# A change to a kernel

A Trainium2 kernel in raw Bass for eight cores. Each change is traced through the code before it is run; then its result is given, and at the end why.

## The inputs

From the reference program:

~~~python
D_MODEL = 1024
BATCH = 1
SEQ = 512
DEPTH = 1
N_MEM = 256
EPS = 1e-6
ATTN_HEADS = 8
ATTN_KV_HEADS = 2
ATTN_HEAD_DIM = 64
WINDOW = 128
ATTN_BLOCK = 128
REL_BUCKETS = 32
REL_MAX_DIST = 128
DN_HEADS = 8
DN_KEY_DIM = 64
DN_VALUE_DIM = 64
DN_CONV = 5
DN_CHUNK = 64
MEM_HEADS = 4
MEM_HEAD_DIM = 128
D_FF = 2816
FFN_CONV = 3
N_BRANCH = 3
ATTN_Q = ATTN_HEADS * ATTN_HEAD_DIM
ATTN_KV = ATTN_KV_HEADS * ATTN_HEAD_DIM
DN_QK = DN_HEADS * DN_KEY_DIM
DN_V = DN_HEADS * DN_VALUE_DIM
MEM_Q = MEM_HEADS * MEM_HEAD_DIM
IN_SPLITS = (ATTN_Q, ATTN_KV, ATTN_KV, DN_QK, DN_QK, DN_V, DN_V, 2 * DN_HEADS, 2 * DN_HEADS, MEM_Q, N_BRANCH * D_MODEL)
D_IN = sum(IN_SPLITS)
kernel_name = "hybrid_gated_swa_deltanet_memory_encoder"
_drawn_inputs = setup_inputs
def setup_inputs(seed: int = 0) -> dict:
    key = jax.random.key(seed)
    ks = jax.random.split(key, 26)
    f32 = jnp.float32
    L = DEPTH
    def nrm(k, shape, scale):
        return jax.random.normal(k, shape, f32) * scale
    def gain(k, shape):
        return 1.0 + 0.05 * jax.random.normal(k, shape, f32)
    dt = jnp.exp(jax.random.uniform(ks[9], (L, 2, DN_HEADS), f32, math.log(1e-3), math.log(1e-1)))
    return {
        "x": nrm(ks[0], (BATCH, SEQ, D_MODEL), 1.0),
        "mem": nrm(ks[1], (BATCH, N_MEM, D_MODEL), 1.0),
        "rel_bias_table": nrm(ks[2], (REL_BUCKETS, ATTN_HEADS), 0.5),
        "norm_mix_g": gain(ks[3], (L, D_MODEL)),
        "w_in": nrm(ks[4], (L, D_MODEL, D_IN), D_MODEL ** -0.5),
        "attn_q_norm_g": gain(ks[5], (L, ATTN_HEAD_DIM)),
        "attn_k_norm_g": gain(ks[6], (L, ATTN_HEAD_DIM)),
        "attn_sink": nrm(ks[7], (L, ATTN_HEADS), 1.0),
        "dn_conv_w": nrm(ks[8], (L, DN_CONV, 2 * DN_QK + DN_V), DN_CONV ** -0.5),
        "dn_a_log": jnp.log(jax.random.uniform(ks[10], (L, 2, DN_HEADS), f32, 1.0, 16.0)),
        "dn_dt_bias": dt + jnp.log(-jnp.expm1(-dt)),
        "dn_out_norm_g": gain(ks[11], (L, DN_VALUE_DIM)),
        "mem_norm_g": gain(ks[12], (L, D_MODEL)),
        "mem_w_kv": nrm(ks[13], (L, D_MODEL, 2 * MEM_Q), D_MODEL ** -0.5),
        "mem_q_norm_g": gain(ks[14], (L, MEM_HEAD_DIM)),
        "mem_k_norm_g": gain(ks[15], (L, MEM_HEAD_DIM)),
        "w_br_attn": nrm(ks[16], (L, ATTN_Q, D_MODEL), ATTN_Q ** -0.5),
        "w_br_dn": nrm(ks[17], (L, DN_V, D_MODEL), DN_V ** -0.5),
        "w_br_mem": nrm(ks[18], (L, MEM_Q, D_MODEL), MEM_Q ** -0.5),
        "w_out": nrm(ks[19], (L, D_MODEL, D_MODEL), D_MODEL ** -0.5),
        "norm_ffn_g": gain(ks[20], (L, D_MODEL)),
        "ffn_w_up": nrm(ks[21], (L, D_MODEL, 2 * D_FF), D_MODEL ** -0.5),
        "ffn_conv_w": nrm(ks[22], (L, FFN_CONV, 2 * D_FF), FFN_CONV ** -0.5),
        "ffn_conv_b": nrm(ks[23], (L, 2 * D_FF), 0.01),
        "ffn_w_down": nrm(ks[24], (L, D_FF, D_MODEL), D_FF ** -0.5),
    }
def setup_inputs(seed=0):
    import zlib
    import numpy as np
    out = dict(_drawn_inputs(seed))
    spreads = {}
    factors = {'attn_q_norm_g': 8.0,
     'attn_k_norm_g': 8.0,
     'attn_sink': 8.0,
     'dn_out_norm_g': 15.179,
     'mem_norm_g': 8.0,
     'mem_q_norm_g': 8.0,
     'mem_k_norm_g': 8.0,
     'ffn_conv_b': 30.087,
     'rel_bias_table': 8.0,
     'norm_ffn_g': 6.062}
    for name, (base, spread) in spreads.items():
        noise = np.random.default_rng([zlib.crc32(name.encode()), seed]).standard_normal(out[name].shape)
        drawn = base * np.exp(spread * noise) if base else spread * noise
        out[name] = __import__('jax').numpy.asarray(drawn.astype(out[name].dtype))
    for name, factor in factors.items():
        out[name] = (out[name] * factor).astype(out[name].dtype)
    return out
~~~

## The kernel

This version passes the check below. Parts that the changes do not touch are left out, as marked.

~~~python
import numpy as np
import concourse.bass as bass
from concourse import mybir
from contextlib import ExitStack
CORES = 8
D, SEQ, P = 1024, 512, 128
KT = D // P
N_MEM = 256
MT = N_MEM // P
D_FF = 2816
EPS = 1e-6
AH, AKV, AD = 8, 2, 64
WINDOW, BUCKETS, MAX_DIST = 128, 32, 128
DH, DK = 8, 64
TAPS, CHUNK = 5, 64
MH, MD = 4, 128
ATTN_Q, ATTN_KV, DN_W, MEM_Q = AH * AD, AKV * AD, DH * DK, MH * MD
C_AQ = 0
C_AKV = C_AQ + ATTN_Q
C_DN = C_AKV + 2 * ATTN_KV
C_DZ = C_DN + 3 * DN_W
C_BA = C_DZ + DN_W
C_MQ = C_BA + 4 * DH
C_GATE = C_MQ + MEM_Q
NEG = -1e30
HB = 4
LEVELS = 6
OWN = SEQ // CORES
T = OWN + 2
HALF = T // 2
HALO = TAPS // 2
PIECE = CHUNK + 2 * HALO
OTHERS = CORES - 1
OWN_W = T + 2 * HALO
XW = 548
BANK_W = XW // 2
CONV_W = BANK_W - 2 * HALO
XT = 5
OWN_COLS = OWN_W
DQ_W = HALF + CHUNK + 2 * HALO + 3
TILES = 5
CW = TILES * P
FREE_COL = CW - CHUNK
SLOTS = 6
KEYS = 2 * P + T
BIAS_N = KEYS + T
X_COL = [0] + [OWN_W + P * t for t in range(XT - 1)]
X_N = [OWN_W] + [P] * (XT - 2) + [XW - OWN_W - P * (XT - 2)]
# ... lines 49 to 54 stand in the diff
WHOLE_FROM, WHOLE_EVERY = 6, 4
def piece_column(j):
    return OWN_W + PIECE * (j - 1)
def places(core):
    ahead = [(OWN * j + 1, 1) for j in range(core + 1, CORES)]
    before = [(OWN * j - 1, 0) for j in range(core)]
    return ahead + before
def slot_tile(s):
    return 0 if s < 2 else s - 1
KEY_GROUPS = ((0, P), (P, T), (P + T, P))
CONST_COLS = {}
# ... lines 66 to 76 left out
    upto, after, incl, strict = [], [], [], []
    use = np.zeros((2, P, SLOTS))
    for s in range(SLOTS):
        back = direction[s][half][:, None] == 1
# ... lines 81 to 99 left out
    own = OWN * core - 1 + n
# ... lines 101 to 104 left out
    key = OWN * core - 1 - WINDOW + np.arange(KEYS)
# ... lines 106 to 129 left out
N_PARAM = PARAM_AT
def product_units(key):
# ... lines 132 to 143 stand in the diff
        return [("mem_w_kv", 2 * i, 2, [(512 * key[1], 512)]) for i in range(4)]
    if kind == "by":
# ... lines 146 to 150 left out
    if kind == "down":
        return [("ffn_w_down", i, 1, [(0, D)]) for i in range(FT)]
# ... lines 153 to 159 stand in the diff
POOL_SCALES = 3
SQUARES = 4
LANE_APART = 7
# ... lines 163 to 169 stand in the diff
    fine, n = pieces(*key), PARTS[key[0]] // 2
    return [fine[i:i + n] for i in range(0, len(fine), n)]
def flat(steps):
    return sum((s if isinstance(s, list) else [s] for s in steps), [])
# ... lines 174 to 179 left out
def lane_stages(slots, apart):
    each = [slot_stages(s) for s in slots]
    length = max(apart * k + len(st) for k, st in enumerate(each))
    return [sum((st[i - apart * k] for k, st in enumerate(each) if 0 <= i - apart * k < len(st)), []) for i in range(length)]
WEIGHTS = {"decs": 0.5, "dec": 0.9, "levw": 0.65, "levy": 1.25, "uw": 1.3, "mn": 1.4, "chain": 1.3, "scanv": 2, "scans": 2, "attn_s": 2.2, "mscore": 1.7,
# ... lines 185 to 206 stand in the diff
    others = halves("gate", 0, 0) + halves("gate", 0, 1) + halves("z")
    attention = [("mkT",), ("qT",), ("aT",), ("mqT",)] + [("bias_keys", i) for i in range(4)] + [("mscore",), ("attn_s", 0), ("attn_m", 0), ("attn_e", 0), ("mscale",), ("attn_d", 0),
# ... lines 209 to 216 left out
    fill = flat(fill)
    lane = lane_stages((2, 3, 4, 5, 0, 1), LANE_APART)
    first = next(i for i, stage in enumerate(lane) if ("mn", 5, 1) in stage) + 1
    for k, st in enumerate([("state0",)] + [("chain", k) for k in range(1, OTHERS)]):
# ... lines 221 to 225 left out
    for st in lane:
# ... lines 227 to 235 left out
    merge, first, second = halves("by", 2, 1), pieces("wout", 0), pieces("wout", 1)
# ... lines 237 to 246 left out
ORDER = walk_order()
G_FIRST, D_FIRST, U_FIRST, NTH, UNITS, LAST_USE, UNIT_DONE = {}, {}, {}, {}, [], [], []
# ... lines 249 to 251 left out
    D_FIRST[STEP] = D_AT
# ... lines 253 to 269 left out
    return sum(ends_unit(o) for o in ORDER[:ORDER.index(step)])
def ring_places(n, *more, units=range(len(UNITS))):
    queue, out, places_ = [(i, None, 0) for i in range(n)], {}, n
# ... lines 273 to 277 left out
        slot, before, nth = queue.pop(0)
# ... lines 279 to 288 left out
RAW_PLACE = ring_places(RAW_N, *zip(RAW_SINCE, RAW_MORE))
# ... lines 290 to 292 left out
for NUMBER, (_, BEFORE, _) in RAW_PLACE.items():
# ... lines 294 to 302 left out
for NUMBER, (_, BEFORE, _) in HI_PLACE.items():
# ... lines 304 to 314 left out
def encoder_layer(nc, W, out, stop=None):
    F, R = mybir.dt.float32, mybir.dt.float32r
    ALU, ACT, AX = mybir.AluOpType, mybir.ActivationFunctionType, mybir.AxisListType
    X = AX.X
    order = ORDER if stop is None else ORDER[:stop]
    n_units = sum(map(ends_unit, order))
    ctx = ExitStack()
    with ctx:
        base = (nc.sbuf_base + 31) // 32 * 32
        end = nc.sbuf_usable_end
        at_end = [0]
        def place(name, shape, offset, dt=F):
            size = int(np.prod(shape[1:])) * 4
            at_end[0] = (offset + size + 31) // 32 * 32
            assert base + offset + size <= end, (name, base + offset + size, end)
            return nc.alloc_sbuf_tensor_at(name, shape, dt, offset=base + offset)
        def after(name, shape, dt=F):
            return place(name, shape, at_end[0], dt)
        def signal(name):
            return ctx.enter_context(nc.semaphore(name))
# ... lines 335 to 340 left out
        hown_hi = after("hown_hi", [P, KT, OWN_COLS], R)
        hown_lo = after("hown_lo", [P, KT, OWN_COLS], R)
# ... lines 343 to 347 left out
        st_a = after("st_a", [P, 16])
        st_d = after("st_d", [P, TILES + 1, DH])
        st_m = after("st_m", [P, 16])
        st_o = after("st_o", [P, DH])
        st_s = after("st_s", [P, 8, 4])
        g_slot = after("g_slot", [P, SLOTS, DH])
        b_slot = after("b_slot", [P, SLOTS, DH])
# ... lines 355 to 360 stand in the diff
        x0 = at_end[0]
        key_squares = place("key_squares", [P, SQUARES, DN_W], late0)
        at_end[0] = x0
        dn_nat = after("dn_nat", [P, 2 * TILES + 1, DN_W])
        l0 = at_end[0]
# ... lines 366 to 368 left out
        xt = place("xt", [P, XT, D], x0)
        hT_hi = place("hT_hi", [P, KT, XW], l0, R)
# ... lines 371 to 382 stand in the diff
        ba = after("ba", [P, TILES, 32])
        sp = after("sp", [P, 2, TILES, 16])
        w_ba = after("w_ba", [P, KT, 4 * DH])
# ... lines 386 to 394 left out
        kk, ku = dec, dec
        nn = after("nn", [P, 4, HB, CHUNK])
# ... lines 397 to 408 stand in the diff
        o1 = after("o1", [P, 2, HB, CHUNK])
        zs = after("zs", [P, DN_W])
# ... lines 411 to 418 left out
        hkey_hi = after("hkey_hi", [P, KT, 2, P], R)
        hkey_lo = after("hkey_lo", [P, KT, 2, P], R)
# ... lines 421 to 428 left out
        y_hi = after("y_hi", [P, 3, 4, T], R)
        y_lo = after("y_lo", [P, 3, 4, T], R)
# ... lines 431 to 436 stand in the diff
        w_hi_more = after("w_hi_more", [P, HI_MORE[0], UNIT], R)
        assert at_end[0] <= room_end
        at_end[0] = here
# ... lines 440 to 444 left out
        xo = place("xo", [T, D], l0)
        g_ffn = after("g_ffn", [T, D])
# ... lines 447 to 460 stand in the diff
        bias_rows = nc.dram_tensor("bias_rows", (AH, BIAS_N), F)
        def const(name, rows=slice(0, P), cols=None):
            c0, n = CONST_COLS[name]
            lo, hi = (0, n) if cols is None else cols
            return cst[rows, c0 + lo:c0 + hi]
# ... lines 466 to 470 left out
        def param(name, i=0, n=1, rows=slice(0, P)):
            return par[rows, PARAM_COLS[name] + i:PARAM_COLS[name] + i + n]
        g_full, d_full = signal("g_full"), signal("d_full")
        g_free = [signal(f"g_free{i}") for i in range(G_N)]
        d_free = [signal(f"d_free{i}") for i in range(D_N)]
# ... lines 476 to 479 left out
        ident_in, gmix_in, params_in, consts_in, mem_in, gmem_in, ba_in, table_in, bias_out, bias_in, xo_in, gffn_in, stored = (signal(n) for n in (
            "ident_in", "gmix_in", "params_in", "consts_in", "mem_in", "gmem_in", "ba_in", "table_in", "bias_out", "bias_in", "xo_in", "gffn_in", "stored"))
        table_ready, ss_made, var_made, sqrt_made, x_scaled, m_scaled, part_hi, hown_made = (signal(n) for n in (
            "table_ready", "ss_made", "var_made", "sqrt_made", "x_scaled", "m_scaled", "part_hi", "hown_made"))
        hkey_made = signal("hkey_made")
        tap_made, dn_silu, ba_rounded, ba_split, sp_made, softplus_made, beta_made, slots_made = (signal(n) for n in (
            "tap_made", "dn_silu", "ba_rounded", "ba_split", "sp_made", "softplus_made", "beta_made", "slots_made"))
        dn_inverse, dn_scaled, a_scaled, mk_scaled, mq_scaled, bias_masked, keys_scaled, keys_squared = (signal(n) for n in (
# ... lines 488 to 493 stand in the diff
        ua_made, conv_made, silu_made, glu_made, y2_in, pads_zero, out_made = (signal(n) for n in (
            "ua_made", "conv_made", "silu_made", "glu_made", "y2_in", "pads_zero", "out_made"))
# ... lines 496 to 499 left out
        for st in ORDER:
# ... lines 501 to 503 left out
            elif st[0] in ("attn_o", "mout", "h2T"):
                HI_AT[st] = hi_count
# ... lines 506 to 511 stand in the diff
            return NTH[st]
        def f_level(s, hb, l):
# ... lines 514 to 541 left out
        def runs_of(src, first, step, n):
            v = src[:, first:first + CHUNK]
            return bass.AP(tensor=v.tensor, offset=v.offset, ap=[v.ap[0], [step, n], [1, CHUNK]])
        def compact(dst, first, n):
            return dst[:, P + CHUNK * (first - 1):P + CHUNK * (first - 1 + n)].rearrange("p (j n) -> p j n", j=n)
        def decay_of(kind, s, hb, rows=slice(0, P)):
# ... lines 548 to 550 left out
        def _(sync):
            ident = CONST_COLS["upto"][0]
            sync.dma_start(xt[:, 0, :], W["xs"][0]).then_inc(x_in[0], 16)
            sync.dma_start(g_mix[:], W["norm_mix_g"].to_broadcast([P, D])).then_inc(gmix_in, 16)
            sync.dma_start(cst[:, 0:ident], W["consts"][:, 0:ident]).then_inc(ident_in, 16)
            for t in range(1, XT):
                sync.dma_start(xt[:, t, :], W["xs"][t]).then_inc(x_in[t], 16)
            sync.dma_start(par[:], W["params"]).then_inc(params_in, 16)
            def load_unit(u):
                slot, before, _ = RAW_PLACE[u]
# ... lines 561 to 563 left out
                elif u in RAW_SINCE:
                    for f in area_fills(RAW_SINCE.index(u)):
                        sync.wait_ge(d_free[f % D_N], f // D_N + 1)
                sync.dma_start(raw_of(u), W["stream"][u]).then_inc(raw_loaded[slot], 16)
            done = min(RAW_N, n_units)
# ... lines 569 to 576 stand in the diff
                    sync.wait_ge(d_free[fx % D_N], fx // D_N + 1)
            sync.dma_start(mx[:], W["mem"].rearrange("(t p) d -> p t d", p=P)).then_inc(mem_in, 16)
            sync.dma_start(g_mem[:], W["mem_norm_g"].to_broadcast([P, D])).then_inc(gmem_in, 16)
            seen = 0
            for st in order:
                if st[0] == "bias_a":
                    f = D_FIRST[st]
                    sync.wait_ge(d_free[f % D_N], f // D_N + 1)
                    sync.dma_start(bias_rows.ap(), bT[0:AH, :]).then_inc(bias_out, 16)
                if st == pieces("mkv", 1)[-1]:
                    sync.wait_ge(bias_out, 16)
                    sync.wait_ge(g_full, G_FIRST[st[1]] + MT)
# ... lines 589 to 609 left out
        def _(pe):
# ... lines 611 to 629 left out
            def transposes(f, sources, perm, rows):
                bank = d_claim(f)
                keep_clock(bank)
                for i, src in enumerate(sources):
                    last = nc.tensor.transpose(bank[:, i * rows:(i + 1) * rows], src, perm)
                last.then_inc(d_full, 1)
# ... lines 636 to 642 left out
            def product_piece(key, i, part_):
# ... lines 644 to 663 left out
                if u in WHOLE:
# ... lines 665 to 669 left out
                    for k in range(nk):
                        if parts > 1 and part_ != k * (parts - 1):
                            continue
                        src = yd[:, k0 + k, :] if kind == "by" else m_[:, k0 + k, :] if kind == "wout" else h2_whole[:, k0 + k, :]
# ... lines 674 to 679 left out
                for k in range(nk):
                    kt = k0 + k
                    for n in range(3):
                        if (3 * k + n) * parts // (3 * nk) != part_:
# ... lines 684 to 699 stand in the diff
                            for b in range(MT):
                                last = mm(banks[b][:, :], x_[:, kt, b * P:(b + 1) * P], w[:, k, :], start=start, stop=stop)
# ... lines 702 to 707 stand in the diff
                            rows, src = T, (h2_hi, h2_lo)[part][:, kt, :]
                        for b in range(f_count):
# ... lines 710 to 712 left out
                elif part_ == parts - 1:
# ... lines 714 to 729 stand in the diff
            def decs(s, hb):
# ... lines 731 to 734 left out
                mm(bank[:, 0:HB * CHUNK], slot_mask("after", s), dec[:, b, 0].rearrange("p h c -> p (h c)"), start=True, stop=True).then_inc(d_full, 1)
            def dec_(s, hb):
                f, t = D_FIRST[st], slot_tile(s)
                banks = [d_claim(f + p) for p in range(2)]
# ... lines 739 to 881 left out
            for st in order:
# ... lines 883 to 913 left out
                        last = nc.tensor.transpose(bank[:, 32 * t:32 * t + 32], baT[:, t * P:(t + 1) * P], const("ident", slice(0, 4 * DH), (0, 4 * DH)))
                    last.then_inc(d_full, 1)
                elif kind == "gates_b":
                    bank = d_claim(f)
                    pe.wait_ge(slots_made, 1)
# ... lines 919 to 925 left out
                    for kind_, mask in enumerate(("upto", "after")):
                        for s in range(SLOTS):
                            o = 8 * SLOTS + (kind_ * SLOTS + s) * 8
                            last = mm(bank[:, o:o + 8], slot_mask(mask, s), g_slot[:, s, :], start=True, stop=True)
# ... lines 930 to 939 stand in the diff
                    for c in range(4):
# ... lines 941 to 1039 left out
                        last = nc.tensor.transpose(bank[:, c * P:(c + 1) * P], o_nat[:, c * P:(c + 1) * P], const("ident"))
# ... lines 1041 to 1054 left out
        def _(act):
            steps = [0]
            copy, activation = nc.scalar.copy, nc.scalar.activation
            def link(ins):
                steps[0] += 1
                ins.then_inc(act_step, 1)
                act.wait_ge(act_step, steps[0])
            def splits(place_):
                for u in SPLITS[place_]:
# ... lines 1064 to 1066 left out
                    copy(hi_of(u), raw_of(u)).then_inc(hi_made, 1)
            def filled(f):
                act.wait_ge(d_full, f + 1)
                return db[f % D_N]
            def g_filled(f):
                act.wait_ge(g_full, f + 1)
                return gb[f % G_N]
# ... lines 1074 to 1076 left out
            def free(ins, f):
                ins.then_inc(d_free[f % D_N], 1)
# ... lines 1079 to 1116 stand in the diff
                    copy(baT[:, 0:P].rearrange("p (h n) -> p h n", h=2), runs_of(banks[0], HALO, HALF, 2))
# ... lines 1118 to 1125 stand in the diff
                    g_done(copy(mq_n[0:T, :], g_filled(fg)[0:T, :]), fg)
                elif kind == "mkv":
# ... lines 1128 to 1131 left out
                elif kind == "gate":
                    _, b, h = key
                    dst = tgd[:, h, :] if b == 2 else tg[:, h, :]
                    if b == 2:
                        for fd in range(D_FIRST[("dec", 1, 1)], D_FIRST[("dec", 1, 1)] + 2):
                            act.wait_ge(d_free[fd % D_N], fd // D_N + 1)
                    if b == 1:
                        fy = G_FIRST[("by", 0, h)]
                        act.wait_ge(g_free[fy % G_N], fy // G_N + 1)
# ... lines 1141 to 1152 left out
            for place_, st in enumerate(order):
# ... lines 1154 to 1163 left out
                elif kind == "mxn":
                    act.wait_ge(mem_in, 16)
                    activation(memsq[:], mx[:, a[0], :], ACT.Square, accum_out=st_x[:, 5 + a[0]:6 + a[0]]).then_inc(ss_made, 1)
                    root(st_x[:, 5 + a[0]:6 + a[0]])
                elif kind == "x":
                    for j in range(2):
                        src = filled(f + j)[:, :].rearrange("p (k n) -> p k n", k=4)[:, :, 0:X_N[a[0]]]
                        copy(hT_hi[:, 4 * j:4 * j + 4, X_COL[a[0]]:X_COL[a[0]] + X_N[a[0]]], src).then_inc(part_hi, 1)
                elif kind == "mx":
                    for j in range(2):
                        src = filled(f + j)[:, :].rearrange("p (k n) -> p k n", k=4)
# ... lines 1175 to 1182 stand in the diff
                    act.wait_ge(sp_made, 1)
# ... lines 1184 to 1278 left out
        def _(dve):
            v = nc.vector
            steps = [0]
            def link(ins):
                steps[0] += 1
                ins.then_inc(dve_step, 1)
                dve.wait_ge(dve_step, steps[0])
# ... lines 1286 to 1291 left out
            def filled(f):
                dve.wait_ge(d_full, f + 1)
                return db[f % D_N]
            def g_filled(f):
                dve.wait_ge(g_full, f + 1)
                return gb[f % G_N]
# ... lines 1298 to 1301 left out
            def free(ins, f):
                ins.then_inc(d_free[f % D_N], 1)
            def wide(ap, n=64):
                return ap.unsqueeze(len(ap.shape)).to_broadcast(list(ap.shape) + [n])
# ... lines 1306 to 1320 left out
            def squares(dst, src, d, room_):
                rows, width = src.shape[0], src.shape[1]
                link(v.tensor_tensor(room_[0:rows, 0:width], src, src, ALU.mult))
                link(v.tensor_reduce(dst, room_[0:rows, 0:width].rearrange("p (h d) -> p h d", d=d), X, ALU.add))
            def low_part(dst, bank, hi, n, scale=None):
                dve.wait_ge(part_hi, n + 1)
                if scale is None:
                    return v.tensor_tensor(dst, bank, hi.bitcast(F), ALU.subtract)
                return v.scalar_tensor_tensor(dst, bank, scale, hi.bitcast(F), ALU.mult, ALU.subtract)
# ... lines 1330 to 1339 stand in the diff
                            if j == 4:
                                ins.then_inc(g_free[(fg + b) % G_N], 1)
                        if j < 4:
                            link(ins)
                elif kind == "by":
                    _, b, h = key
                    fy = g_filled(fg)
                    gate = ("gate", b, h)
# ... lines 1348 to 1350 left out
                    if b == 0:
                        v.scalar_tensor_tensor(m_, t_, 1.0, fy[0:T, :], ALU.add, ALU.mult).then_inc(g_free[fg % G_N], 1)
                    else:
                        v.scalar_tensor_tensor(t_, t_, 1.0, fy[0:T, :], ALU.add, ALU.mult).then_inc(g_free[fg % G_N], 1)
# ... lines 1355 to 1373 left out
            for place_, st in enumerate(order):
# ... lines 1375 to 1388 left out
                elif kind == "mxn":
# ... lines 1390 to 1393 left out
                    v.scalar_tensor_tensor(mx[:, m, :], mx[:, m, :], st_x[:, 5 + m:6 + m], g_mem[:], ALU.mult, ALU.mult).then_inc(m_scaled, 1)
                elif kind == "x":
                    for j in range(2):
                        src = filled(f + j)[:, :].rearrange("p (k n) -> p k n", k=4)[:, :, 0:X_N[a[0]]]
                        at = (slice(None), slice(4 * j, 4 * j + 4), slice(X_COL[a[0]], X_COL[a[0]] + X_N[a[0]]))
                        free(low_part(hT_lo[at], src, hT_hi[at], HI_AT[st] + j), f + j)
                elif kind == "mx":
                    for j in range(2):
# ... lines 1402 to 1408 stand in the diff
                    fb = D_FIRST[("baT",)]
                    evacuated(fb)
                    dt = param("dt", 0, 16).unsqueeze(1).to_broadcast([P, TILES, 16])
                    v.tensor_tensor(sp[:, 0], ba[:, :, 16:32], dt, ALU.add).then_inc(sp_made, 1)
                elif kind == "gates_a":
                    dve.wait_ge(softplus_made, 1)
                    link(v.scalar_tensor_tensor(sp[:, 0], sp[:, 0], 0.0, sp[:, 1], ALU.max, ALU.add))
# ... lines 1416 to 1430 stand in the diff
                        evacuated(D_FIRST[("nat", 0 if j == 0 else 2, t)])
                        n = t if j == 0 else TILES
# ... lines 1433 to 1454 left out
                elif kind == "mknorm":
                    by_root(st_m[:, 0:8], ("mknorm", 1))
                    for m in range(MT):
                        x3 = mkn[:, m, :].rearrange("p (h d) -> p h d", d=MD)
                        ins = v.tensor_tensor(x3, x3, wide(st_m[:, 4 * m:4 * m + 4], MD), ALU.mult)
                    ins.then_inc(mk_scaled, 1)
                elif kind == "anorm":
                    link(v.memset(st_a[:], 1.0))
                    g_evacuated(G_FIRST[("aq",)])
# ... lines 1464 to 1480 stand in the diff
                    squares(st_m[0:T, 8:12], mq_n[0:T, :], MD, tmp)
                    mean(st_m[0:T, 8:12], MD)
                elif kind == "mqnorm2":
                    by_root(st_m[0:T, 8:12], ("mqnorm",), MD ** -0.5)
                    x3 = mq_n[0:T, :].rearrange("p (h d) -> p h d", d=MD)
                    v.tensor_tensor(x3, x3, wide(st_m[0:T, 8:12], MD), ALU.mult).then_inc(mq_scaled, 1)
                elif kind == "attn_s":
# ... lines 1488 to 1490 left out
                    else:
                        dve.wait_ge(d_full, D_FIRST[("attn_p", 0)] + 3)
# ... lines 1493 to 1661 left out
        def _(pool):
# ... lines 1663 to 1665 left out
            def link(ins):
                steps[0] += 1
                ins.then_inc(pool_step, 1)
                pool.wait_ge(pool_step, steps[0])
# ... lines 1670 to 1673 left out
            def wide(ap, n=64):
                return ap.unsqueeze(len(ap.shape)).to_broadcast(list(ap.shape) + [n])
            def four(ap):
                return ap.unsqueeze(1).to_broadcast([ap.shape[0], HB, CHUNK])
            def add_output(s, hb):
                f = D_FIRST[("scanv" if s else "scans", s, hb)]
                pool.wait_ge(d_free[f % D_N], f // D_N + 1)
                dst = heads(o_nat[:, 256 * hb:256 * hb + 256])
                if s == 0:
                    say(g_.tensor_copy(dst, o1[:, hb]), o_added)
# ... lines 1684 to 1689 stand in the diff
                f = D_FIRST[st]
                if kind == "hown":
                    for t in range(2):
                        for j in range(2):
                            fx = D_FIRST[("x", t)] + j
                            pool.wait_ge(d_free[fx % D_N], fx // D_N + 1)
                    g_.tensor_copy(hown_hi[:], hT_hi[:, :, 0:OWN_COLS])
                    say(g_.tensor_copy(hown_lo[:], hT_lo[:, :, 0:OWN_COLS]), hown_made)
                elif kind == "hkey":
                    for t in range(2, XT):
                        for j in range(2):
                            fx = D_FIRST[("x", t)] + j
                            pool.wait_ge(d_free[fx % D_N], fx // D_N + 1)
# ... lines 1703 to 1806 left out
    for u, (name, k0, nk, cols) in enumerate(UNITS):
# ... lines 1808 to 1817 left out
    w_ba = np.asarray(inputs["w_in"])[0, :, C_BA:C_BA + 4 * DH]
# ... lines 1819 to 1828 left out
~~~

## The check

Each version is built for the chip and then run in the instruction-level simulator with its race detector on. The run must end, and the outputs must be finite and agree with the reference within bounds. A version can fail by a data race, a semaphore race, a deadlock, NaN or inf, wrong values, a read of memory that it has not written, or a refusal by the build. The simulator fills memory that was never written with NaN and refuses most reads of bytes that still belong to an earlier tile.

## Change 1, to the kernel above

~~~diff
--- before.py
+++ after.py
@@ -49,6 +49,7 @@
 UP_BLOCKS = 2 * D_FF // 512
 FT = D_FF // P
 UNIT = 1024
+DNS_AT = 43008
 RAW_N, HI_N = 5, 3
 RAW_MORE, HI_MORE = (4, 3, 5), (3, 0, 2)
 UP_SPLIT_EARLY = 5
@@ -132,12 +133,10 @@
     kind = key[0]
     if kind == "dn":
         return [("w_in", 0, KT, [(C_DN + DN_W + key[1] * P, P)])]
-    if kind == "dq":
-        return [("w_in", 0, KT, [(C_DN + key[1] * P, P)])]
     if kind == "akv":
         return [("w_in", 4 * i, 4, [(C_AKV, 2 * ATTN_KV)]) for i in range(2)]
-    if kind in ("aq", "mq", "z"):
-        return [("w_in", 2 * i, 2, [({"aq": C_AQ, "mq": C_MQ, "z": C_DZ}[kind], 512)]) for i in range(4)]
+    if kind in ("aq", "mq", "z", "dq"):
+        return [("w_in", 2 * i, 2, [({"aq": C_AQ, "mq": C_MQ, "z": C_DZ, "dq": C_DN}[kind], 512)]) for i in range(4)]
     if kind == "gate":
         return [("w_in", 2 * i, 2, [(C_GATE + (0, 2, 1)[key[1]] * D + 512 * key[2], 512)]) for i in range(4)]
     if kind == "mkv":
@@ -153,7 +152,7 @@
     return []
 G_N, D_N = 4, 4
 G_FILLS = {"dn": 2, "bap": 2, "akv": 3, "mkv": 2, "down": 1}
-D_FILLS = {"x": 2, "mx": 2, "baT": 1, "gates_b": 1, "nat": 1, "kT": 5, "qT": 1, "bias_a": 1, "aT": 3, "attn_s": 4, "attn_p": 3, "attn_o": 1,
+D_FILLS = {"x": 2, "mx": 2, "baT": 1, "gates_b": 1, "nat": 1, "kT": 5, "qcT": 1, "qT": 1, "bias_a": 1, "aT": 3, "attn_s": 4, "attn_p": 3, "attn_o": 1,
            "mqT": 1, "mkT": 2, "mscore": 2, "mtrans": 2, "mout": 1, "decs": 1, "dec": 2, "levw": 1, "levy": 1, "uw": 1, "mn": 2,
            "chain": 2, "scanv": 1, "scans": 1, "zT": 1, "oT": 1, "mgT": 1, "h2T": 1, "upT": 1}
 PRODUCTS = ("dn", "dq", "bap", "akv", "aq", "mkv", "mq", "z", "gate", "by", "wout", "up", "down")
@@ -163,7 +162,8 @@
 BURST = 12
 KEEP_LAST = 18
 KEEP_CLOCK = {"attn_p": 2, "mtrans": 2, "mkT": 2, "aT": 2, "attn_o": 3, "mout": 3, "zT": 2, "oT": 4}
-PARTS = {kind: 6 for kind in ("aq", "mq", "z", "gate", "by", "mkv")}
+PARTS = dict({kind: 6 for kind in ("aq", "mq", "dq", "z", "gate", "by", "mkv")}, akv=12)
+PIECE_US = {"akv": 7.8}
 def pieces(*key):
     return [("piece", key, i, part) for i in range(max(1, len(product_units(key)))) for part in range(PARTS.get(key[0], 1))]
 def halves(*key):
@@ -185,22 +185,24 @@
            "attn_p": 1.3, "attn_o": 1.5, "mout": 2.5, "mtrans": 0.9, "aT": 2, "mkT": 0.9}
 def weight(st):
     if st[0] == "piece":
-        return 1.3 * G_FILLS.get(st[1][0], 1) / PARTS[st[1][0]]
+        return PIECE_US.get(st[1][0], 1.3 * G_FILLS.get(st[1][0], 1)) / PARTS[st[1][0]]
     return WEIGHTS.get(st[0], 0.4)
 def up_steps(b):
     return [("upT", b), ("upG", b)] if b >= 0 else []
 def walk_order():
     order = [("xn", 0), ("xn", 1), ("x", 0), ("xn", 2), ("x", 1), ("xn", 3), ("x", 2), ("xn", 4), ("x", 3), ("x", 4), ("hown",), ("hkey",)]
+    natural = [("nat", 0, t) for t in range(TILES)]
+    beside = {0: [("ba_w",)] + pieces("bap") + [("bias_a",)], 1: [("baT",)], 2: [("mxn", 0), ("gates_s",)], 3: [("mxn", 1), ("gates_a",)], 4: [("mx", 0)],
+              5: [("mx", 1)] + natural, 6: [("dnnorm", 0)], 7: [("kT",)]}
     for c in range(8):
-        order += pieces("dn", c)
-        order += {0: [("bias_a",)], 2: [("mxn", 0)], 3: [("mxn", 1)], 4: [("mx", 0)], 5: [("mx", 1)]}.get(c, [])
-    natural = [("nat", 0, t) for t in range(TILES)]
-    order += pieces("bap") + pieces("dq", 0) + [("baT",)] + pieces("dq", 1) + natural[:2] + pieces("dq", 2) + natural[2:4] + pieces("dq", 3) + natural[4:]
-    order += [("gates_s",), ("dnnorm", 0)] + pieces("akv") + [("gates_a",), ("kT",)]
+        order += pieces("dn", c) + beside[c]
     others = halves("mkv", 1)
-    small = [("gates_b",)] + [("nat", 1, t) for t in range(TILES)] + [("nat", 2, 0)]
-    big = halves("aq") + halves("mq")
-    fill = sum(([a, b] for a, b in zip(big, small)), []) + big[len(small):len(small) + 4] + [("anorm",)] + big[len(small) + 4:]
+    small = [("gates_b",)] + [("nat", 1, t) for t in range(TILES)]
+    big = halves("aq") + halves("dq")
+    fill = sum(([a, b] for a, b in zip(big, small)), []) + big[len(small):]
+    fill += pieces("akv")[:12] + [("qcT",)] + pieces("akv")[12:16] + [("q_silu",)] + pieces("akv")[16:24] + [("nat", 2, 0)]
+    big = halves("mq")
+    fill += big[:2] + [("anorm",)] + big[2:]
     first = halves("mkv", 0)
     fill += first[0:2] + [("anorm2",)] + first[2:4] + [("mqnorm",)] + first[4:6] + [("mqnorm2",)] + first[6:]
     fill += others[0:1] + [("mknorm", 0)] + others[1:2] + [("mknorm", 1)] + others[2:4] + [("mknorm", 2)] + others[4:5] + [("dnnorm", 1)] + others[5:7] + [("dnnorm2",)] + others[7:]
@@ -355,6 +357,8 @@
         e_gl = after("e_gl", [P, SLOTS, 2, 4])
         e_in = after("e_in", [P, 2, SLOTS, DH])
         akv_n = after("akv_n", [P, 3, 2 * ATTN_KV])
+        slot_back = place("slot_back", [P, SLOTS, DH], at_end[0] - 3072)
+        at_end[0] += 3072 - 192
         late0 = at_end[0]
         mkn = after("mkn", [P, MT, MEM_Q])
         mv = after("mv", [P, MT, MEM_Q])
@@ -371,12 +375,11 @@
         hT_lo = after("hT_lo", [P, KT, XW], R)
         dnc0 = at_end[0]
         dnc = after("dnc", [P, 3, XW])
-        dqc = after("dqc", [P, 4, DQ_W])
-        dns = after("dns", [P, 8, CW])
+        dns = place("dns", [P, 8, CW], l0 + DNS_AT)
         dqs = after("dqs", [P, 4, P])
         early0 = at_end[0]
-        mx = place("mx", [P, MT, D], x0)
-        memsq = after("memsq", [P, D])
+        mx = place("mx", [P, MT, D], x0 + 2 * D * 4 + 2 * P * 4 * 8 + 2048)
+        memsq = place("memsq", [P, D], late0)
         at_end[0] = early0
         room = after("room", [P, DN_W])
         baT = after("baT", [4 * DH, CW])
@@ -397,12 +400,13 @@
         nm = after("nm", [P, 4, 2, HB, CHUNK])
         yx = after("yx", [P, 4, 2, HB, CHUNK])
         wx = after("wx", [P, 4, HB, CHUNK])
+        MN = after("MN", [P, OTHERS + 1, 4, 2, CHUNK])
+        mn_end = at_end[0]
+        qT = after("qT", [P, 4, P])
+        S = after("S", [P, 2, 4, DK])
         kt0 = at_end[0]
         kT = after("kT", [P, 4, TILES, P])
-        qT = after("qT", [P, 4, P])
-        MN = after("MN", [P, OTHERS + 1, 4, 2, CHUNK])
-        mn_end = at_end[0]
-        S = after("S", [P, 2, 4, DK])
+        assert kt0 == l0 + DNS_AT + 4 * CW * 4
         at_ = after("at_", [P, 4, HB, CHUNK])
         vn0 = at_end[0]
         vn = after("vn", [P, 2, HB, CHUNK])
@@ -431,6 +435,8 @@
         zT = after("zT", [P, 4, T])
         yd = after("yd", [P, 4, T])
         tg = after("tg", [T, 2, 512])
+        dq_n = place("dq_n", [OWN_W, DN_W], at_end[0] - 4096)
+        dqc = after("dqc", [P, 4, T])
         here = at_end[0]
         raw_more = place("raw_more", [P, RAW_MORE[0], UNIT], bias0)
         w_lo_more = place("w_lo_more", [P, RAW_MORE[0], UNIT], bias0, R)
@@ -447,14 +453,14 @@
         x2 = after("x2", [T, D])
         xn = after("xn", [T, D])
         m_ = after("m_", [P, KT, T])
-        at_end[0] += 2112
         h2_hi = after("h2_hi", [P, KT, T], R)
         h2_lo = after("h2_lo", [P, KT, T], R)
         h2_whole = after("h2_whole", [P, KT, T])
         u_n = after("u_n", [T, 2, 512])
         u_c = after("u_c", [P, 2, 4, OWN])
         act_ = after("act_", [P, FT, OWN])
-        y2 = after("y2", [P, 512])
+        assert at_end[0] <= mn_end - RAW_MORE[1] * UNIT * 4
+        y2 = place("y2", [P, 512], kt0 + 4096)
         scr2 = after("scr2", [T, 2, 512])
         gb = [ctx.enter_context(nc.psum_tensor(f"g_bank{i}", [P, 512], F)) for i in range(G_N)]
         db = [ctx.enter_context(nc.psum_tensor(f"d_bank{i}", [P, 512], F)) for i in range(D_N)]
@@ -488,6 +494,7 @@
             "dn_inverse", "dn_scaled", "a_scaled", "mk_scaled", "mq_scaled", "bias_masked", "keys_scaled", "keys_squared"))
         attn_max, attn_exp, attn_scaled, mem_max, mem_scaled = (signal(n) for n in ("attn_max", "attn_exp", "attn_scaled", "mem_max", "mem_scaled"))
         h2_made = signal("h2_made")
+        q_tap, q_silu = signal("q_tap"), signal("q_silu")
         b_made, em_made, nm_made, kk_made, egl_made, state_made = (signal(n) for n in ("b_made", "em_made", "nm_made", "kk_made", "egl_made", "state_made"))
         vn_made, o_added, o_scaled, m_summed, m_merged, x2_scaled, x2_rooted = (signal(n) for n in (
             "vn_made", "o_added", "o_scaled", "m_summed", "m_merged", "x2_scaled", "x2_rooted"))
@@ -506,6 +513,8 @@
                 hi_count += 1
         def heads(ap):
             return ap.rearrange("p (h d) -> p h d", d=64)
+        def silu_place(c):
+            return dns[:, (c + 4) % 8, :]
         def unit_no(s, hb):
             return 2 * (s % 2) + hb
         def of_nth(st):
@@ -569,8 +578,8 @@
             for u in range(done):
                 load_unit(u)
             sync.dma_start(btab[0:BUCKETS, :], W["rel_bias_table"]).then_inc(table_in, 16)
+            sync.dma_start(w_ba[:], W["w_ba"]).then_inc(ba_in, 16)
             sync.dma_start(cst[:, ident:], W["consts"][:, ident:]).then_inc(consts_in, 16)
-            sync.dma_start(w_ba[:], W["w_ba"]).then_inc(ba_in, 16)
             for t in range(XT):
                 for j in range(2):
                     fx = D_FIRST[("x", t)] + j
@@ -684,16 +693,15 @@
                             continue
                         start, stop = first and k == 0 and n == 0, final and k == nk - 1 and n == 2
                         w, part = ((hi, 0), (hi, 1), (lo, 0))[n]
-                        if kind in ("dn", "dq"):
+                        if kind == "dn":
                             x_ = (hT_hi, hT_lo)[part]
-                            width = BANK_W if kind == "dn" else DQ_W
                             for b in range(f_count):
-                                last = mm(banks[b][:, 0:width], w[:, k, :], x_[:, kt, b * BANK_W:b * BANK_W + width], start=start, stop=stop)
+                                last = mm(banks[b][:, 0:BANK_W], w[:, k, :], x_[:, kt, b * BANK_W:(b + 1) * BANK_W], start=start, stop=stop)
                             continue
                         if kind == "akv":
-                            beside, x_ = (hkey_hi, hkey_lo)[part][:, kt], (hT_hi, hT_lo)[part][:, kt, :]
-                            for b, src in enumerate((beside[:, 0, :], x_[:, HALO:HALO + P], beside[:, 1, :])):
-                                last = mm(banks[b][:, 0:2 * ATTN_KV], src, w[:, k, :], start=start, stop=stop)
+                            beside, x_ = (hkey_hi, hkey_lo)[part][:, kt], (hown_hi, hown_lo)[part][:, kt, :]
+                            for b, src in enumerate((beside[:, 0, :], x_[:, HALO:HALO + T], beside[:, 1, :])):
+                                last = mm(banks[b][0:KEY_GROUPS[b][1], 0:2 * ATTN_KV], src, w[:, k, :], start=start, stop=stop)
                             continue
                         if kind == "mkv":
                             x_ = (memT_hi, memT_lo)[part]
@@ -702,6 +710,8 @@
                             continue
                         if kind in ("aq", "mq", "gate", "z"):
                             rows, src = T, (hown_hi, hown_lo)[part][:, kt, HALO:HALO + T]
+                        elif kind == "dq":
+                            rows, src = OWN_W, (hown_hi, hown_lo)[part][:, kt, :]
                         elif kind == "by":
                             rows, src = T, (y_hi, y_lo)[part][:, key[1], kt, :]
                         else:
@@ -714,16 +724,17 @@
                     last.then_inc(unit_used, 1)
             def ready_for(key):
                 kind = key[0]
-                if kind in ("dn", "dq", "bap", "akv"):
+                if kind in ("dn", "bap", "akv"):
                     if key == ("dn", 0):
                         evacuated(D_FIRST[("x", XT - 1)])
                         evacuated(D_FIRST[("x", XT - 1)] + 1)
                     if kind == "akv":
                         pe.wait_ge(hkey_made, 1)
+                        pe.wait_ge(hown_made, 1)
                 elif kind == "mkv":
                     evacuated(D_FIRST[("mx", MT - 1)])
                     evacuated(D_FIRST[("mx", MT - 1)] + 1)
-                elif kind in ("aq", "mq", "z", "gate"):
+                elif kind in ("aq", "mq", "dq", "z", "gate"):
                     pe.wait_ge(hown_made, 1)
                 elif kind == "by":
                     evacuated((D_FIRST[("attn_o", 1)], D_FIRST[("mout",)], D_FIRST[("oT",)])[key[1]])
@@ -930,10 +941,16 @@
                     last.then_inc(d_full, 1)
                 elif kind == "nat":
                     j, t = a
-                    pe.wait_ge(dn_silu, 4 * j + 4)
+                    if j == 2:
+                        pe.wait_ge(q_silu, 1)
+                    else:
+                        pe.wait_ge(dn_silu, 4 * j + 4)
                     pe.wait_ge(pads_zero, 1)
-                    src = dqs if j == 2 else dns
-                    transposes(f, [src[:, (4 * j + c) % 8, t * P:(t + 1) * P] for c in range(4)], const("ident"), P)
+                    transposes(f, [dqs[:, c, :] if j == 2 else silu_place(4 * j + c)[:, t * P:(t + 1) * P] for c in range(4)], const("ident"), P)
+                elif kind == "qcT":
+                    fq = G_FIRST[("dq",)]
+                    pe.wait_ge(g_free[fq % G_N], fq // G_N + 1)
+                    transposes(f, [dq_n[:, c * P:(c + 1) * P] for c in range(4)], const("ident", slice(0, OWN_W), (0, OWN_W)), OWN_W)
                 elif kind == "kT":
                     pe.wait_ge(dn_scaled, 1)
                     pe.wait_ge(keys_scaled, 1)
@@ -1079,38 +1096,30 @@
             def g_done(ins, f):
                 ins.then_inc(g_free[f % G_N], 1)
             def silu_of(c):
-                if c < 8:
-                    fc = G_FIRST[("dn", c)]
-                    for b in range(2):
-                        act.wait_ge(g_free[(fc + b) % G_N], (fc + b) // G_N + 1)
-                    src = dnc[:, c % 3, :]
-                    activation(dns[:, c, 0:P].rearrange("p (h n) -> p h n", h=2), runs_of(src, 0, HALF, 2), ACT.Silu)
-                    for first, n in ((1, 3), (4, 4)):
-                        ins = activation(compact(dns[:, c, :], first, n), runs_of(src, piece_column(first), PIECE, n), ACT.Silu)
-                    ins.then_inc(dn_silu, 1)
-                else:
-                    fc = G_FIRST[("dq", c - 8)]
-                    act.wait_ge(g_free[fc % G_N], fc // G_N + 1)
-                    activation(dqs[:, c - 8, :].rearrange("p (h n) -> p h n", h=2), runs_of(dqc[:, c - 8, :], 0, HALF, 2), ACT.Silu).then_inc(dn_silu, 1)
+                fc = G_FIRST[("dn", c)]
+                for b in range(2):
+                    act.wait_ge(g_free[(fc + b) % G_N], (fc + b) // G_N + 1)
+                src = dnc[:, c % 3, :]
+                activation(silu_place(c)[:, 0:P].rearrange("p (h n) -> p h n", h=2), runs_of(src, 0, HALF, 2), ACT.Silu)
+                for first, n in ((1, 3), (4, 4)):
+                    ins = activation(compact(silu_place(c), first, n), runs_of(src, piece_column(first), PIECE, n), ACT.Silu)
+                ins.then_inc(dn_silu, 1)
             def product_out(key):
                 kind = key[0]
                 fg = G_FIRST[key]
-                if kind in ("dn", "dq"):
-                    c = key[1] + (8 if kind == "dq" else 0)
-                    if key == ("dn", 0):
+                if kind == "dn":
+                    c = key[1]
+                    if c == 0:
                         act.wait_ge(params_in, 16)
                     wcol = param("conv", HALO * 12 + (c + 4) % 12)
-                    if kind == "dn":
-                        if c >= 3:
-                            act.wait_ge(dn_silu, c - 2)
-                        for b in range(2):
-                            bank = g_filled(fg + b)
-                            activation(dnc[:, c % 3, b * BANK_W:b * BANK_W + CONV_W], bank[:, HALO:HALO + CONV_W], ACT.Identity, scale=wcol).then_inc(tap_made, 1)
-                    else:
-                        activation(dqc[:, key[1], 0:DQ_W - 2 * HALO], g_filled(fg)[:, HALO:DQ_W - HALO], ACT.Identity, scale=wcol).then_inc(tap_made, 1)
+                    if c >= 3:
+                        act.wait_ge(dn_silu, c - 2)
+                    for b in range(2):
+                        bank = g_filled(fg + b)
+                        activation(dnc[:, c % 3, b * BANK_W:b * BANK_W + CONV_W], bank[:, HALO:HALO + CONV_W], ACT.Identity, scale=wcol).then_inc(tap_made, 1)
                     if c:
                         silu_of(c - 1)
-                    if c == 11:
+                    if c == 7:
                         silu_of(c)
                 elif kind == "bap":
                     banks = [g_filled(fg + b)[0:4 * DH, :] for b in range(2)]
@@ -1118,8 +1127,10 @@
                     g_done(copy(compact(baT, 1, 3), runs_of(banks[0], piece_column(1) + HALO, PIECE, 3)), fg)
                     g_done(copy(compact(baT, 4, 4), runs_of(banks[1], piece_column(4) + HALO - BANK_W, PIECE, 4)), fg + 1)
                 elif kind == "akv":
-                    for b in range(3):
-                        g_done(copy(akv_n[:, b, :], g_filled(fg + b)[:, 0:2 * ATTN_KV]), fg + b)
+                    for b, (_, n) in enumerate(KEY_GROUPS):
+                        g_done(copy(akv_n[0:n, b, :], g_filled(fg + b)[0:n, 0:2 * ATTN_KV]), fg + b)
+                elif kind == "dq":
+                    g_done(copy(dq_n[:], g_filled(fg)[0:OWN_W, :]), fg)
                 elif kind == "aq":
                     g_done(copy(aq_n[0:T, :], g_filled(fg)[0:T, :]), fg)
                 elif kind == "mq":
@@ -1175,8 +1186,19 @@
                         copy(memT_hi[:, 4 * j:4 * j + 4, P * a[0]:P * a[0] + P], src).then_inc(part_hi, 1)
                 elif kind == "bias_a":
                     free(copy(bT[0:AH, :], filled(f)[0:AH, 0:BIAS_N]), f)
+                elif kind == "ba_w":
                     act.wait_ge(ba_in, 16)
                     copy(ba_hi[:], w_ba[:]).then_inc(ba_rounded, 1)
+                elif kind == "qcT":
+                    bank = filled(f)
+                    for c in range(4):
+                        activation(dqc[:, c, :], bank[:, c * OWN_W + HALO:c * OWN_W + HALO + T], ACT.Identity, scale=param("conv", HALO * 12 + c)).then_inc(q_tap, 1)
+                elif kind == "q_silu":
+                    fq = D_FIRST[("qcT",)]
+                    act.wait_ge(d_free[fq % D_N], fq // D_N + 1)
+                    act.wait_ge(pads_zero, 1)
+                    src = dqc[:].rearrange("p c (h n) -> p c h n", h=2)
+                    activation(dqs[:].rearrange("p c (h n) -> p c h n", h=2)[:, :, :, 0:HALF], src, ACT.Silu).then_inc(q_silu, 1)
                 elif kind == "baT":
                     free(copy(ba[:].rearrange("p t c -> p (t c)"), filled(f)[:, 0:32 * TILES]), f)
                 elif kind == "gates_s":
@@ -1330,10 +1352,10 @@
             def product_out(key):
                 kind = key[0]
                 fg = G_FIRST[key]
-                if kind in ("dn", "dq"):
-                    c = key[1] + (8 if kind == "dq" else 0)
-                    runs = [(b, dnc[:, c % 3, b * BANK_W:b * BANK_W + CONV_W], CONV_W) for b in range(2)] if kind == "dn" else [(0, dqc[:, key[1], 0:DQ_W - 2 * HALO], DQ_W - 2 * HALO)]
-                    dve.wait_ge(tap_made, 2 * c + 2 if c < 8 else 16 + c - 7)
+                if kind == "dn":
+                    c = key[1]
+                    runs = [(b, dnc[:, c % 3, b * BANK_W:b * BANK_W + CONV_W], CONV_W) for b in range(2)]
+                    dve.wait_ge(tap_made, 2 * c + 2)
                     for j in (0, 1, 3, 4):
                         for b, y, n in runs:
                             ins = v.scalar_tensor_tensor(y, g_filled(fg + b)[:, j:j + n], param("conv", j * 12 + (c + 4) % 12), y, ALU.mult, ALU.add)
@@ -1402,7 +1424,16 @@
                         src = filled(f + j)[:, :].rearrange("p (k n) -> p k n", k=4)
                         at = (slice(None), slice(4 * j, 4 * j + 4), slice(P * a[0], P * a[0] + P))
                         free(low_part(memT_lo[at], src, memT_hi[at], HI_AT[st] + j), f + j)
-                elif kind == "bias_a":
+                elif kind == "qcT":
+                    bank = filled(f)
+                    dve.wait_ge(q_tap, 4)
+                    for j in (0, 1, 3, 4):
+                        for c in range(4):
+                            ins = v.scalar_tensor_tensor(dqc[:, c, :], bank[:, c * OWN_W + j:c * OWN_W + j + T], param("conv", j * 12 + c), dqc[:, c, :], ALU.mult, ALU.add)
+                        if j < 4:
+                            link(ins)
+                    free(ins, f)
+                elif kind == "ba_w":
                     dve.wait_ge(ba_rounded, 1)
                     v.tensor_tensor(ba_lo[:], w_ba[:], ba_hi[:].bitcast(F), ALU.subtract).then_inc(ba_split, 1)
                 elif kind == "gates_s":
@@ -1416,15 +1447,17 @@
                     v.scalar_tensor_tensor(sp[:, 0], sp[:, 0], -1.0, ealog[:].unsqueeze(1).to_broadcast([P, TILES, 16]), ALU.mult, ALU.mult).then_inc(sp_made, 1)
                     dve.wait_ge(sp_made, 2)
                     dve.wait_ge(beta_made, 1)
+                    dve.wait_ge(consts_in, 16)
+                    ahead, back = (const(name).unsqueeze(2).to_broadcast([P, SLOTS, DH]) for name in ("forward", "backward"))
                     for src, dst in ((ba[:, :, 0:16], b_slot), (sp[:, 0], g_slot)):
-                        for s in range(SLOTS):
-                            t = slot_tile(s)
-                            v.tensor_scalar(dst[:, s, :], src[:, t, 0:8], const("forward", cols=(s, s + 1)), None, ALU.mult)
-                        link(v.tensor_copy(st_o[:], src[:, 0, 0:8]))
-                        for s in range(SLOTS):
-                            t = slot_tile(s)
-                            ins = v.scalar_tensor_tensor(dst[:, s, :], src[:, t, 8:16], const("backward", cols=(s, s + 1)), dst[:, s, :], ALU.mult, ALU.add)
-                    ins.then_inc(slots_made, 1)
+                        own, other = src[:, 0:1, :].to_broadcast([P, 2, 16]), src[:, 1:TILES, :]
+                        for first, last, mine in ((0, 2, own), (2, SLOTS, other)):
+                            v.tensor_tensor(dst[:, first:last, :], mine[:, :, 0:8], ahead[:, first:last, :], ALU.mult)
+                            ins = v.tensor_tensor(slot_back[:, first:last, :], mine[:, :, 8:16], back[:, first:last, :], ALU.mult)
+                        link(ins)
+                        ins = v.tensor_tensor(dst[:], dst[:], slot_back[:], ALU.add)
+                        link(ins)
+                    v.tensor_copy(st_o[:], g_slot[:, 0, :]).then_inc(slots_made, 1)
                 elif kind == "dnnorm":
                     j = a[0]
                     for t in range(TILES if j == 0 else 1):
@@ -1464,17 +1497,17 @@
                     for b in range(3):
                         g_evacuated(G_FIRST[("akv",)] + b)
                     squares(st_a[0:T, 0:AH], aq_n[0:T, :], AD, room)
-                    for kg in range(3):
-                        squares(st_a[:, AH + 2 * kg:AH + 2 * kg + 2], akv_n[:, kg, 0:ATTN_KV], AD, room)
+                    for kg, (_, n) in enumerate(KEY_GROUPS):
+                        squares(st_a[0:n, AH + 2 * kg:AH + 2 * kg + 2], akv_n[0:n, kg, 0:ATTN_KV], AD, room)
                     mean(st_a[:, 0:14], AD)
                 elif kind == "anorm2":
                     by_root(st_a[:, 0:14], ("anorm",))
                     link(v.tensor_scalar(st_a[0:T, 0:AH], st_a[0:T, 0:AH], AD ** -0.5, None, ALU.mult))
                     x3 = heads(aq_n[0:T, :])
                     v.tensor_tensor(x3, x3, wide(st_a[0:T, 0:AH]), ALU.mult)
-                    for kg in range(3):
-                        x3 = heads(akv_n[:, kg, 0:ATTN_KV])
-                        ins = v.tensor_tensor(x3, x3, wide(st_a[:, AH + 2 * kg:AH + 2 * kg + 2]), ALU.mult)
+                    for kg, (_, n) in enumerate(KEY_GROUPS):
+                        x3 = heads(akv_n[0:n, kg, 0:ATTN_KV])
+                        ins = v.tensor_tensor(x3, x3, wide(st_a[0:n, AH + 2 * kg:AH + 2 * kg + 2]), ALU.mult)
                     ins.then_inc(a_scaled, 1)
                 elif kind == "mqnorm":
                     g_evacuated(G_FIRST[("mq",)])
@@ -1684,6 +1717,7 @@
                 else:
                     say(g_.tensor_tensor(dst, dst, o1[:, hb], ALU.add), o_added)
             g_.memset(dns[:, :, FREE_COL:CW], 0.0)
+            g_.memset(dqs[:], 0.0)
             say(g_.memset(baT[:, FREE_COL:CW], 0.0), pads_zero)
             for place_, st in enumerate(order):
                 kind, a = st[0], st[1:]
~~~

### Trace

**Step 1. The hunks.**
- `DNS_AT = 43008` is a new constant.
- `dq` becomes a token-major product: 4 units of 512 columns.
- `qcT` takes one D bank.
- `PARTS` gains `dq` (6) and `akv` (12), and `PIECE_US` gives `akv` a weight.
- `walk_order` moves `bap`, `baT`, the gates and `nat 0` between the `dn` products. `dq`, `qcT`, `akv`, `q_silu` and `nat 2` go into the fill.
- SBUF: `slot_back` lies over `akv_n`. `dns`, `mx`, `memsq`, `kT` and `y2` move. `dq_n` and `dqc` lie over `tg`.
- New semaphores are `q_tap` and `q_silu`. `silu_place` rotates `dns` by 4.
- The `w_ba` load goes ahead of the constants.
- PE reads `hown` for the middle `akv` group and for `dq`.
- ACT and DVE get `ba_w`, `qcT` and `q_silu` work; `gates_a` is vectorised.
- `akv_n` is used by `KEY_GROUPS` rows. Pool clears `dqs`.

**Step 2. `slot_back` over `akv_n`.** `akv_n` is 3·256·4 = 3072 bytes, so `at_end[0] - 3072` is its start. `slot_back` takes 6·8·4 = 192 bytes, and `at_end[0] += 3072 - 192` restores the end. Could the `akv` copy overwrite it too early? Each last read has `link(ins)`. DVE later does the `dn` 4 to 7 taps, whose `g_free` gates the PE fills before `akv`, and ACT waits for `akv`'s `g_full`. That closes it.

**Step 3. `gates_a`.** Slots 0 and 1 use tile 0 through `own`; slots 2..5 use `src[:, 1:TILES, :]`, tiles 1..4, which agrees with `slot_tile`. All operands are SBUF and start at partition 0. `consts_in` is waited for. The last add is linked before the `st_o` copy raises `slots_made`, so both slot buffers are complete by then.

**Step 4. The query path.** `dq` gives 70 rows (`OWN_W`) by 512 in one bank. ACT copies them to `dq_n` and raises `g_free`; PE waits for it. `qcT` writes 4·70 = 280 columns in one bank. ACT makes four centre taps (`q_tap` reaches 4), and DVE starts after `dve.wait_ge(q_tap, 4)`, so ACT and DVE do not read that bank together. Taps 0, 1, 3 and 4 are linked between. The last read at j=4, c=3 covers 214..279, inside 280. `free(ins, f)` then lets `q_silu` go on. It writes 2 runs of 33 in each 128-column row, and the rest is Pool's zeros under `pads_zero`. `nat 2` waits for `q_silu`.

**Step 5. `tg` as scratch.** `tg` is 4096 bytes, `dq_n` 2048, and `dqc` 4·66·4 = 1056, so both lie inside `tg`. ACT rewrites `tg` at a gate only after its own `q_silu`, and PE's read of `dq_n` precedes `qcT`'s `d_full`. `here` is now 992 bytes before `tg`'s end. The lines right after `at_end[0] = here` are left out.

**Step 6. `dns` and `kT`.** From `l0`: `hT_hi` 17536, `hT_lo` to 35072, `dnc` 6576 more to 41648, padded to 41664. So 43008 is clear of `hT_hi`, `hT_lo` and `dnc`. `dns` ends at 63488. The assertion puts `kT` at `l0`+53248, i.e. `dns[4:8]`, the keys under `silu_place`. `kT` is 10240 bytes and ends at 63488. PE has finished the `nat 0` transposes before `dn_scaled`, so overwriting the keys is sound. Values stay in `dns[0:4]`, under `MN`, `qT` and `S`, until `nat 1`, which the fill places before `qT`.

**Step 7. `akv`.** It has two units of 12 parts. With `nk` = 4, `(3 * k + n) * 12 // 12` gives one product per part. The middle group has T = 66 rows, and the norms now use `KEY_GROUPS` rows only, over an `st_a` memset to 1. `ready_for` gained the `hown_made` wait.

**Step 8. `ba_w`.** The load signals `ba_in`, ACT rounds, and DVE waits for `ba_rounded` before raising `ba_split`. The step stands before `bap`. PE's own wait for `ba_split` is in lines left out.

**Step 9. `mx`.** The new place is `x0 + 2 * D * 4 + 2 * P * 4 * 8 + 2048` = `x0` + 8192 + 8192 + 2048 = `x0` + 18432. Its size is 2·1024·4 = 8192, so it ends at `x0` + 26624.

What lies there? `at_end[0] = x0`, then `dn_nat` takes 11·512·4 = 22528 bytes, and `l0 = at_end[0]` follows, so `l0` = `x0` + 22528. `hT_hi` is placed at `l0`. The last 4096 bytes of `mx` are then `hT_hi` bytes 0..4095: all of k-tile 0 (2192 bytes) and 1904 bytes of k-tile 1. Before the change `mx` ended at `x0` + 8192, well below `l0`. Lines 366 to 368 stand between and are left out; the printed lines give `l0` no other value.

**Step 10. Is the overlap ordered?** The DMA on sync waits for the `x` banks' `d_free`: `sync.wait_ge(d_free[fx % D_N], fx // D_N + 1)`. That shows `hT_hi` and `hT_lo` were written, but not that PE or Pool has read them. PE's `dn` 0 waits for the same evacuations, and `dn` 0..7 read `x_[:, kt, ...]` for kt 0 and 1. `hown` on Pool copies `hT_hi[:, :, 0:OWN_COLS]` after those `d_free` waits too. No wait on sync follows any of these reads. The Trainium skill's DMA page says the ordering available is a wait on a semaphore by the issuing engine before it issues; none here names PE or Pool. So the DMA write meets these reads unordered, and later `dn` products would take `mem` data as activations. `mxn` also scales `mx` in place with DVE, writing the same bytes during `dn` 2 and 3.

**Step 11. The rest.** `memsq` at `late0` is under `mkn`, written later. `mx` also covers half of `xt` tile 4, whose transposes the sync waits do cover. `y2` at `kt0 + 4096` is a late buffer, over `kT`.

**Step 12. Weighing.** The query path, the gates and `kT` close by their lines. The `mx` placement does not: on the printed offsets it runs 4096 bytes into `hT_hi` while PE and Pool read it, on every schedule. The race detector should meet it before the values are compared. The doubt is a possible reassignment of `l0` in lines 366 to 368. The forecast is a data race.

Verdict before the run: it fails with a data race (chance of passing: 40 in 100).

### Result

The version failed with a data race.

~~~text
RaceCondition: Single-core race (core 0)
WRITE(mx_84) without proper synchronization with prior op READ(hT_hi_79) which is Pool instruction #8, but this WRITE is only synchronized with Pool instructions through #4. The current op is SDMA packets on HWDGE queue of SP (qSPDynamicHW) engines 0,1,2,3,4,5,6,7,8,9,10,11,12,13,14,15 (#16 on engine 0).
Prior Instruction I-7668 :  PL TensorCopy wait:S[d_free3]>=1 out=[dt.float32r@hown_hi_54_set:[[560, 128], [1, 560]]] in=[dt.float32r@hT_hi_79_set:[[4384, 128], [548, 8], [1, 70]]] 
Current Instruction I-182 :  SP DMACopy wait:S[d_free1]>=3 out=[dt.float32@mx_84_set:[[2048, 128], [1024, 2], [1, 1024]]] in=[dt.float32@in_mem_set:[[1024, 128], [131072, 2], [1, 1024]]] queue=qSPDynamicHW mode=Copy oob_is_err=True cce_op=AluOpType.bypass single_packet=False ant_dge_precooked=True  update:S[mem_in]+=16
~~~

## Trying a fix

Step 9 of the trace found the overlap and step 10 its missing order: `WRITE(mx_84)` is the `mem` DMA and `READ(hT_hi_79)` is Pool's `hown` copy. The changed offset of `mx` set it off. Returning it to `x0` clears all `hT_hi` readers and retains the covered `xt` overlap.

~~~diff
--- before.py
+++ after.py
@@ -379,5 +379,5 @@
         dqs = after("dqs", [P, 4, P])
         early0 = at_end[0]
-        mx = place("mx", [P, MT, D], x0 + 2 * D * 4 + 2 * P * 4 * 8 + 2048)
+        mx = place("mx", [P, MT, D], x0)
         memsq = place("memsq", [P, D], late0)
         at_end[0] = early0
~~~

`mx` now ends 8192 bytes after `x0`, below `l0`, over `xt` tiles 0 and 1, whose transposes the sync waits cover. The new risk is `nat` 0, whose output shares these bytes earlier than before; PE still transposes `mx` 1 first, and a wait for the `nat` bank orders its output after that read. `memsq` stays at `late0`. A second fault among the many moved buffers could still show, but the printed lines suggest none. Chance of passing: 77 in 100.

The patched version passed the check.

The run confirms the placement: with `mx` at `x0` no race is left, and the values agree; the patched version was not run on a chip. The patch cures the fault without added order. It gives up the new place of `mx`, which again shares bytes with `dn_nat` rows 0 to 3, the output of `nat` 0. A wait alone was no alternative: `mxn` 0 needs the data before `dn` 3.

## Why change 1 failed

The rule, from the code and the message: a DMA over reused bytes must be ordered after their last reads, not just their writes. The waits on `d_free` of the `x` fills follow the reads of `xt` and the writes of `hT_hi`, and DVE's `low_part` reads of `hT_hi`, but none of the reads of `hT_hi` by PE or Pool. Before the change `mx` lay over `xt` tiles 0 and 1, for which those waits suffice.

A chip would be harmed: ACT's `mxn` waits for `mem_in` before its `dn` 3 taps, and PE needs those banks back before `dn` 5. So at least `dn` 5 to 7 would read `mem` data as activations (not run).

The trace in hindsight. The forecast of a data race was right, and steps 9 and 10 decided it.

Step 10 has a false statement: "writing the same bytes during `dn` 2 and 3". `mxn` 0 scales `mx[:, 0, :]`, bytes 18432..22527 from `x0`, which end just below `hT_hi`; only `mxn` 1, after `dn` 3, writes the overlapped 4096 bytes. Its "after those `d_free` waits too" is also too wide: Pool's `hown` waits for the fills of `x` 0 and 1 only, not for all that sync waits for; the race is the same.

Step 9's doubt about left-out lines after `l0` is settled: the message shows the collision. Step 8 left PE's `ba_split` wait open, and step 5 the use of `here`; the run of the patched version raised nothing there.

To carry over. When a buffer is moved into reused space, add up its end against the next live buffer, and check that the DMA filling it waits for that buffer's readers on every engine, not only for its writers.
